# Two-layer network block with spatial mixing, state-space scan and gated feed-forward

A Trainium2 kernel in raw Bass, and a series of changes to it. Each change is traced through the code, then its result is given.

The weight matrices of `STAGES` are streamed as `TILES` tiles in the order of `ORDER`, through a ring of `RING` = 4 slots in `RAW`, `WHI` and `WLO`. SP loads a tile, ScalarE copies it to `WHI`, VectorE writes the remainder to `WLO`, and TensorE multiplies into two-bank accumulators in `PS`; `raw_in`, `hi_ready`, `lo_ready` and `split_used` order these steps. On ScalarE and VectorE, `section` handles one tile and advances `done[0]`, and `until` issues sections so that each engine stays ahead of the column it will take. Between sections the engines normalise, apply activations, add residuals and build the tables of the state-space layer, many of them in views that share memory at different times. Named semaphores order the engines, and `step` makes an engine wait for its own last result.

## The inputs

The reference program's inputs, by name, type and shape:

~~~text
x: float32 [1, 256, 2048]
p: float32 [2, 1, 256, 256]
norm_mix: float32 [2, 2048]
norm_ffn: float32 [2, 2048]
norm_ple: float32 [2, 2048]
norm_final: float32 [2048]
gm_w_in: float32 [1, 2048, 4096]
gm_ln_g: float32 [1, 2048]
gm_ln_b: float32 [1, 2048]
gm_w_s: float32 [1, 16, 128, 128]
gm_b_s: float32 [1, 16, 128]
gm_w_out: float32 [1, 2048, 2048]
s5_w_in: float32 [1, 2048, 2048]
s5_a_re: float32 [1, 128, 64]
s5_a_im: float32 [1, 128, 64]
s5_log_dt: float32 [1, 128]
s5_b_re: float32 [1, 128, 64, 16]
s5_b_im: float32 [1, 128, 64, 16]
s5_c_re: float32 [1, 128, 16, 64]
s5_c_im: float32 [1, 128, 16, 64]
s5_d: float32 [1, 2048]
s5_w_out: float32 [1, 2048, 4096]
ffn_w1: float32 [2, 2048, 5632]
ffn_w3: float32 [2, 2048, 5632]
ffn_w2: float32 [2, 5632, 2048]
ple_w_gate: float32 [2, 2048, 2048]
ple_w_proj: float32 [2, 256, 2048]
~~~

## The kernel

This version passes the check below. Parts that the changes do not touch are left out, as marked.

~~~python
import math
from contextlib import ExitStack
import concourse.bass as bass
from concourse import mybir
F32 = mybir.dt.float32
F32R = mybir.dt.float32r
I32 = mybir.dt.int32
ACT = mybir.ActivationFunctionType
ALU = mybir.AluOpType
AX = mybir.AxisListType
P = 128
TOK = 256
D = 2048
KB = D // P
DFF = 5632
NW = 512
QB = NW // P
NT = D // NW
TK = 2
RING = 4
PLE = 256
EPS = 1e-6
HEADS = 16
FA, FB = 6, 5
GROUPS = 128
CH = 16
ST = 64
T = 8
NC = TOK // T
PAIRS = GROUPS // 2
QP = 4
GB = 8
DUOS = KB // 2
DP = 2 * QP
STAGES = [("v", NT, 8), ("us", NT, 8), ("out0", NT, 8),
          ("up0a", 2 * FA, 8), ("dn0a", NT, 2 * FA), ("up0b", 2 * FB, 8), ("dn0b", NT, 2 * FB), ("gate0", NT, 9),
          ("win", NT, 8), ("out1", 2 * NT, 8),
          ("up1a", 2 * FA, 8), ("dn1a", NT, 2 * FA), ("up1b", 2 * FB, 8), ("dn1b", NT, 2 * FB), ("gate1", NT, 9)]
PROJ_AT = 4
EARLY = [(n, j) for js in ((0, 1, 2, 3), (4, 5)) for n in (0, 1) for j in js]
EARLY += [(2, j) for j in range(6)] + [(0, 6), (1, 6), (0, 7), (1, 7), (2, 6), (2, 7)]
def plan():
    order = []
    for name, cols, depth in STAGES:
        if name == "out1":
            order += [(name, n, j) for n, j in EARLY]
            order += [(name, n, j) for n in range(3, cols) for j in range(depth)]
        else:
            order += [(name, n, j) for n in range(cols) for j in range(depth)]
    return order
ORDER = plan()
TILES = len(ORDER)
INDEX = {key: t for t, key in enumerate(ORDER)}
DEPTH_OF = {name: depth for name, _, depth in STAGES}
def start(stage, n=0):
    return INDEX[stage, n, 0]
def end(stage, n):
    return INDEX[stage, n, DEPTH_OF[stage] - 1] + 1
def odd_up(stage, n):
    return stage[:2] == "up" and n % 2 == 1
def taken_by_dve(stage, n):
    return stage[:2] in ("dn",) or stage == "out0" or odd_up(stage, n)
COLUMNS = sorted(((end(s, n), s, n) for s, cols, _ in STAGES for n in range(cols)))
ACT_COUNT, Z_COUNT, X_COUNT = {}, {}, {}
for _, s_, n_ in COLUMNS:
    if not taken_by_dve(s_, n_):
        ACT_COUNT[s_, n_] = len(ACT_COUNT) + 1
    if s_ in ("us", "gate0", "gate1") or odd_up(s_, n_) or (s_ == "out1" and n_ % 2):
        Z_COUNT[s_, n_] = len(Z_COUNT) + 1
    if s_ in ("out0", "gate0", "gate1") or s_[:2] == "dn" or (s_ == "out1" and n_ % 2):
        X_COUNT[s_, n_] = len(X_COUNT) + 1
BANKS, OWNER = {}, {}
for s_, n_, j_ in ORDER:
    if j_ == 0:
        if (s_, n_) == ("out1", 2):
            BANKS[s_, n_] = 4
        else:
            c_ = len(OWNER)
            BANKS[s_, n_] = 2 * (c_ % 2)
            OWNER[c_] = (s_, n_)
TURN_OF = {key: c for c, key in OWNER.items()}
QUADS = [("x", n, n, 4 * n, 0, None, 4 + 2 * (n % 2)) for n in range(NT)]
def quads(stage, cols, block, row, after, per=1):
    for i, n in enumerate(cols):
        QUADS.append((stage, n, i, block + 4 * i, row, end(stage, n) + after, 4))
quads("us", range(NT), 16, None, 1)
quads("out0", range(NT), 0, 2, 1)
quads("up0a", range(1, 2 * FA, 2), 16, None, 1)
quads("up0b", range(1, 2 * FB, 2), 16, None, 1)
quads("dn0b", range(NT), 0, 4, 1)
quads("gate0", range(NT), 24, 1, 2)
quads("out1", range(1, 2 * NT, 2), 24, 3, 2)
quads("up1a", range(1, 2 * FA, 2), 0, None, 1)
quads("up1b", range(1, 2 * FB, 2), 0, None, 1)
quads("dn1b", range(NT), 24, 5, 1)
FIRST_Q = {}
for i_, q_ in enumerate(QUADS):
    FIRST_Q.setdefault(q_[0], i_)
AFTER = {q_[5]: i_ for i_, q_ in enumerate(QUADS) if q_[5] is not None}
VAL1 = FIRST_Q["out1"]
QUADS[VAL1] = QUADS[VAL1][:6] + (6,)
OPERAND = {"v": (0, "x"), "us": (0, "x"), "out0": (16, "us"), "up0a": (0, "out0"), "dn0a": (16, "up0a"),
           "up0b": (0, "out0"), "dn0b": (16, "up0b"), "gate0": (0, "dn0b"), "win": (24, "gate0"), "out1": (0, None),
           "up1a": (24, "out1"), "dn1a": (0, "up1a"), "up1b": (24, "out1"), "dn1b": (0, "up1b"), "gate1": (24, "dn1b")}
RMS = {"v": 0, "us": 0, "up0a": 1, "up0b": 1, "gate0": 2, "win": 3, "up1a": 4, "up1b": 4, "gate1": 5}
BUILD_A = [start("up0a", 2 * b) + 9 for b in range(FA)] + [start("dn0a", n) + 5 for n in range(NT)]
BUILD_A += [start("up0b", 2 * b) + 9 for b in range(FB)] + [start("dn0b") + 5]
BUILD_B = [t + 3 for t in BUILD_A]
CT_AT = [start("out0") + 12 + 4 * r for r in range(4)]
MIX_AT = [start("us", n) + 6 for n in range(NT)]
SET_AT = start("v", 1)
WT_AT = [start("v", 2) + 2, start("v", 2) + 6]
PT1_AT = start("up1a") + 5
W0 = start("win")
UT_AT = [W0 + 8 * n + 8 for n in range(NT)]
INTO_AT = [W0 + 8 * (d // 2) + 15 + d % 2 for d in range(DUOS)]
OUT_AT = [W0 + 8 * (d // 2) + 18 + 2 * (d % 2) for d in range(DUOS)]
DSET = [0, 1, 2, 0, 1, 0, 1, 0]
def set_before(d):
    return max((e for e in range(d) if DSET[e] == DSET[d]), default=None)
class Chain:
    def __init__(self, eng, sem):
        self.eng, self.sem, self.n = eng, sem, 0
    def __call__(self, ins):
        ins.then_inc(self.sem, 1)
        self.n += 1
        self.eng.wait_ge(self.sem, self.n)
def trunk(nc, x, p, norm_mix, norm_ffn, norm_ple, norm_final, gm_w_in, gm_ln_g, gm_ln_b, gm_w_s, gm_b_s,
# ... lines 129 to 131 left out
    with ctx:
        def sem(name):
            return ctx.enter_context(nc.semaphore(name))
        KBYTE = 1024
        ARENA = 207 * KBYTE
        base = (nc.sbuf_base + 63) // 64 * 64
        arena = ctx.enter_context(nc.sbuf_tensor("arena", [P, ARENA // 4], F32))
        top = [base]
        def place(name, shape, dt=F32, at=None):
            size = 4
            for s in shape[1:]:
                size *= s
            if at is None:
                at = top[0]
                top[0] += (size + 31) // 32 * 32
                assert top[0] <= base + ARENA, name
            return nc.alloc_sbuf_tensor_at(name, shape, dt, offset=at)
        X = place("X", [P, 2, D])
        op_at = top[0]
        OP = place("OP", [P, 40, 2 * TOK], F32R)
        RAW = place("RAW", [P, RING, TK * NW])
        WHI = place("WHI", [P, RING, TK * NW], F32R)
        WLO = place("WLO", [P, RING, TK * NW], F32R)
        s_at = top[0]
        S = place("S", [P, 2, NW])
        Z = place("Z", [P, 2, NW])
        pt_at = top[0]
        PT = place("PT", [P, 2, 2 * TOK], F32R)
        IDENT = place("IDENT", [P, P])
        VEC = place("VEC", [P, 8, KB])
        RC = place("RC", [P, 7, 2])
        ROOT = place("ROOT", [P, 2])
        MS = place("MS", [P, 2])
        MSQ = place("MSQ", [P, 2])
        RHO = place("RHO", [P, PAIRS])
        STAT = place("STAT", [P, 2, 4 * 6])
        MV = place("MV", [P, 2, 2])
        LNR = place("LNR", [P, 2, 1])
        EPSB = place("EPSB", [P, 1])
        BSC = place("BSC", [P, HEADS])
        MASKC = place("MASKC", [P, CH])
        HALF = place("HALF", [P, 2])
# ... lines 174 to 176 left out
        def f_view(name, shape, off, dt=F32):
            size = 4
            for s in shape[1:]:
                size *= s
            assert off * KBYTE + size <= 48 * KBYTE + 512, name
            return place(name, shape, dt, at=f_at + int(off * KBYTE))
        def op_view(name, shape, off, dt=F32):
            return place(name, shape, dt, at=op_at + int(off * KBYTE))
        WN = op_view("WN", [P, HEADS, P], 32)
        NAT = op_view("NAT", [P, P], 40)
        AN = op_view("AN", [PAIRS, 3, P], 41)
        LDN = op_view("LDN", [PAIRS, 2], 43)
        BS = op_view("BS", [HEADS, P], 43.5)
        PN = op_view("PN", [P, 2, PLE], 44)
        IOTA = op_view("IOTA", [P, 3, 32], 46)
        LG = op_view("LG", [P, 2, D], 64)
        V = f_view("V", [P, 2, D], 0)
        WT = f_view("WT", [P, HEADS, P], 16)
        LAMA = f_view("LAMA", [P, 2, PAIRS, T], 24)
        LAMD = f_view("LAMD", [P, 2, PAIRS, T], 28)
        PW = f_view("PW", [P, 18, PAIRS], 32)
        LP = f_view("LP", [P, 2, T + 1, PAIRS], 36.5)
        SCR = f_view("SCR", [P, 4, 4, PAIRS], 41.25)
        FAC = f_view("FAC", [P, 2, PAIRS], 46.5)
        TURN = f_view("TURN", [P, 2, PAIRS], 47)
        SA = f_view("SA", [P, 3, PAIRS], 47.5)
        PI = f_view("PI", [P, PAIRS], 48.25, I32)
        ROT = op_view("ROT", [P, 2, PAIRS, NC], 64)
        CN = f_view("CN", [P, 2, KB, ST], 0)
        CT = f_view("CT", [P, 2, PAIRS, CH], 8)
        RA = f_view("RA", [P, 2, PAIRS // 2, NC // 2], 32)
        RB = f_view("RB", [P, 2, PAIRS // 2, NC // 2], 36)
        ROTP = f_view("ROTP", [P, 5, 2, PAIRS], 42)
        QT = f_view("QT", [P, QP, 2, CH, T], 16)
        DT = f_view("DT", [P, QP, 2, CH, T], 20)
        QS = f_view("QS", [P, QP, 2, P], 32)
        EXP = f_view("EXP", [P, T, CH, T], 36)
        TA = f_view("TA", [P, QP, CH, T], 40)
        TB = f_view("TB", [P, QP, CH, T], 42)
        BBAR = f_view("BBAR", [P, 2, QP, CH], 44)
        BB = f_view("BB", [P, 2, QP, 2 * CH], 44.5)
        DG = f_view("DG", [P, CH, T], 45.5)
        BRAW = f_view("BRAW", [P, 2, QP, CH], 46)
        TQ = [f_view(f"TQ{i}", [P, 2, QP, 2, P], 8 * i) for i in range(2)]
        TD = [f_view(f"TD{i}", [P, 2, QP, 2, P], 16 + 8 * i) for i in range(2)] + [op_view("TD2", [P, 2, QP, 2, P], 8)]
        TKK = [f_view(f"TK{i}", [P, 2, GB, P], 32 + 8 * i) for i in range(2)] + [op_view("TK2", [P, 2, GB, P], 16)]
        TE = [op_view(f"TE{i}", [P, 2, DP, NC], 32 + 2 * i) for i in range(2)]
        CA = op_view("CA", [P, 2, DP * NC], 36)
        CB = op_view("CB", [P, 2, DP * NC], 38)
        CV = op_view("CV", [P, 2, DP * NC], 40)
        SD = [op_view(f"SD{i}", [P, 2, DP, NC], 42 + 2 * i) for i in range(2)]
        RT = [op_view(f"RT{i}", [P, DP, NC], 46 + i) for i in range(2)]
        UC = place("UC", [P, QB, T, NC], at=pt_at)
        UP = [op_view(f"UP{i}", [P, QB, GB, NC], 24 + 4 * i) for i in range(2)]
        YP = place("YP", [P, DP, 2, NC], at=s_at)
        YG = place("YG", [P, 2, T, NC], at=s_at + 2 * KBYTE)
        VAL = f_view("VAL", [P, 2, NW], 0)
        GF = f_view("GF", [P, D], 0)
        ON = f_view("ON", [P, 2, D], 8)
        PS = ctx.enter_context(nc.psum_tensor("PS", [P, 8, NW], F32))
        tabq = nc.dram_tensor("tabq", (KB, P, QP * 2 * P), F32).ap()
        tabd = nc.dram_tensor("tabd", (KB, P, QP * 2 * P), F32).ap()
        tabk = nc.dram_tensor("tabk", (KB, P, T * P), F32).ap()
        tabe = nc.dram_tensor("tabe", (2, P, PAIRS * NC), F32).ap()
        ud = nc.dram_tensor("ud", (NT, QB, P, T * NC), F32).ap()
        yd = nc.dram_tensor("yd", (DUOS, 2 * GB, CH, T, NC), F32).ap()
        raw_in = [sem(f"raw_in{s}") for s in range(RING)]
        hi_ready = sem("hi_ready")
        lo_ready = sem("lo_ready")
        split_used = sem("split_used")
        act_took = sem("act_took")
        z_ready = sem("z_ready")
        x_ready = sem("x_ready")
# ... lines 250 to 325 left out
        def acc(stage, n):
            b = BANKS[stage, n]
            return PS[:, b:b + 2, :]
# ... lines 329 to 349 left out
        def _(sp):
            done = [0]
            def load():
                t = done[0]
                w, k, col = weight_of(*ORDER[t])
                if t >= RING:
                    sp.wait_ge(lo_ready, t - (RING - 1))
                sp.dma_start(RAW[:, t % RING, :].rearrange("p (k n) -> p k n", k=TK),
                             w.rearrange("(k p) n -> p k n", p=P)[:, k:k + TK, col:col + NW]).then_inc(raw_in[t % RING], 16)
                done[0] += 1
            def loads_to(t):
                while done[0] <= min(t, TILES - 1):
                    load()
            def load_x(n):
                sp.dma_start(X[:, :, NW * n:NW * n + NW],
                             x[0].rearrange("(h p) d -> p h d", p=P)[:, :, NW * n:NW * n + NW]).then_inc(x_in[n], 16)
# ... lines 366 to 372 left out
            load_x(3)
            loads_to(start("out0") + 7)
            sp.wait_ge(mixed, NT)
            for ri, cw in enumerate((s5_c_re, s5_c_im)):
                sp.dma_start(CN[:, ri, :, :], cw[0].rearrange("(b g) c s -> (g c) b s", g=GB)).then_inc(c_in, 16)
            def load_b(b):
                if b:
                    sp.wait_ge(b_used, b)
                for ri, bw in enumerate((s5_b_re, s5_b_im)):
                    sp.dma_start(BRAW[:, ri, :, :], bw[0].rearrange("(q g) s c -> (g s) q c", g=2)[:, QP * b:QP * b + QP, :]
                                 ).then_inc(b_in, 16)
            loads_to(start("out0") + 12)
            load_b(0)
            for i in range(4):
                loads_to(start("up0a") + 8 + 2 * i)
                if i == 0:
                    sp.wait_ge(rot_ready, 1)
                ri, half = i // 2, i % 2
                size = PAIRS // 2 * NC
                sp.dma_start(tabe[ri, :, size * half:size * half + size],
                             ROT[:, ri, PAIRS // 2 * half:PAIRS // 2 * (half + 1), :].rearrange("p q k -> p (q k)")
                             ).then_inc(rot_out, 16)
            for b in range(KB):
                loads_to(BUILD_A[b] + 6)
                if b + 1 < KB:
                    load_b(b + 1)
                loads_to(BUILD_A[b] + 10)
                sp.wait_ge(qs_ready, b + 1)
                sp.dma_start(tabq[b], QS[:, :, :, :].rearrange("p q r n -> p (q r n)")).then_inc(q_out, 16)
                sp.wait_ge(d_ready, b + 1)
                sp.dma_start(tabd[b], DT[:, :, :, :, :].rearrange("p q r c j -> p (q r c j)")).then_inc(d_out, 16)
                loads_to(BUILD_B[b] + 11)
                sp.wait_ge(exp_ready, b + 1)
                sp.dma_start(tabk[b], EXP[:, :, :, :].rearrange("p j c i -> p (j c i)")).then_inc(k_out, 16)
            def duo(table, d):
                return table[2 * d:2 * d + 2].rearrange("b p n -> p b n")
            def load_tq(d):
                if d >= 2:
                    sp.wait_ge(in_done, d - 1)
                sp.dma_start(TQ[d % 2][:, :, :, :, :].rearrange("p b q r n -> p b (q r n)"), duo(tabq, d)).then_inc(tq_in[d % 2], 16)
            def load_te(d):
                if d >= 2:
                    sp.wait_ge(sd_ready, d - 1)
                sp.dma_start(TE[d % 2][:, :, :, :].rearrange("p r q k -> p r (q k)"),
                             tabe.rearrange("r p n -> p r n")[:, :, DP * NC * d:DP * NC * (d + 1)]).then_inc(te_in[d % 2], 16)
            def load_td(d):
                if set_before(d) is not None:
                    sp.wait_ge(out_of, set_before(d) + 1)
                sp.dma_start(TD[DSET[d]][:, :, :, :, :].rearrange("p b q r n -> p b (q r n)"), duo(tabd, d)).then_inc(td_in[DSET[d]], 16)
            def load_tk(d):
                sp.dma_start(TKK[DSET[d]][:, :, :, :].rearrange("p b g n -> p (b g) n"),
                             tabk[2 * d:2 * d + 2].rearrange("b (g c) (j n) -> (c j) (b g) n", g=GB, j=T)).then_inc(td_in[DSET[d]], 16)
            g0 = start("gate0")
            loads_to(g0 + 10)
            sp.wait_ge(split_used, end("dn0b", NT - 1))
            sp.wait_ge(rot_out, 16 * 4)
            sp.wait_ge(q_out, 16 * KB)
            sp.wait_ge(d_out, 16 * KB)
            sp.wait_ge(k_out, 16 * KB)
            load_tq(0)
            loads_to(g0 + 12)
            load_te(0)
            loads_to(g0 + 14)
            load_td(0)
            loads_to(g0 + 18)
            load_tk(0)
            loads_to(g0 + 21)
            load_tq(1)
            loads_to(g0 + 23)
            load_te(1)
            loads_to(g0 + 26)
            load_td(1)
            loads_to(g0 + 29)
            load_tk(1)
            loads_to(W0 + 9)
            sp.wait_ge(split_used, W0)
            load_td(2)
            loads_to(W0 + 12)
            load_tk(2)
            def store_u(n):
                sp.wait_ge(uc_ready, n + 1)
                sp.dma_start(ud[n].rearrange("m p n -> p m n"), UC[:, :, :, :].rearrange("p m j k -> p m (j k)")).then_inc(ud_in, 16)
            def spread_u(n, h):
                sp.wait_ge(ud_in, 16 * (n + 1))
                if n >= 2:
                    sp.wait_ge(out_of, 2 * n - 2)
                sp.dma_start(UP[n % 2][:, 2 * h:2 * h + 2, :, :].rearrange("p m g k -> p (m g) k"),
                             ud[n, 2 * h:2 * h + 2].rearrange("m (g c) (j k) -> (c j) (m g) k", g=GB, j=T)).then_inc(up_in[h], 16)
            def store_y(d):
                sp.wait_ge(yp_ready, d + 1)
                sp.dma_start(yd[d].rearrange("g c i k -> (c i) g k"), YP[:, :, :, :].rearrange("p q g k -> p (q g) k")).then_inc(yd_in, 16)
            def gather_y(d):
                sp.wait_ge(yd_in, 16 * (d + 1))
                if d:
                    sp.wait_ge(y_ready, d)
                sp.dma_start(YG[:, :, :, :].rearrange("p b i k -> p b (i k)"),
                             yd[d].rearrange("(b g) c i k -> (g c) b (i k)", b=2)).then_inc(yg_in, 16)
            for g in range(13, 62):
                loads_to(W0 + g)
                for n in range(NT):
                    if g == 8 * n + 18:
# ... lines 474 to 482 left out
                for d in range(3, DUOS):
                    if g == OUT_AT[set_before(d)] - W0 + 9:
                        load_td(d)
                    if g == OUT_AT[set_before(d)] - W0 + 10:
                        load_tk(d)
                for d in range(DUOS):
                    if g == OUT_AT[d] - W0 + 9:
                        store_y(d)
                    if g == OUT_AT[d] - W0 + 10:
                        gather_y(d)
            loads_to(start("up1a") + 4)
            sp.dma_start(PN[:, :, :], p[1, 0].rearrange("(h p) d -> p h d", p=P)).then_inc(p1_in, 16)
            loads_to(start("gate1") + 4)
            sp.dma_start(GF[:, :], norm_final.unsqueeze(0).to_broadcast([P, D])).then_inc(g_in, 16)
            loads_to(TILES)
            rows = lambda th: out[0, P * th:P * th + P, :]
            sp.wait_ge(on_v, 1)
# ... lines 500 to 506 left out
        def _(pool):
            step = Chain(pool, pool_chain)
            G_ = nc.gpsimd
# ... lines 510 to 607 left out
            def decay(d):
                G_.tensor_copy(RT[d % 2][:, :, 1:NC],
                               RHO[:, DP * d:DP * d + DP].unsqueeze(2).to_broadcast([P, DP, NC - 1])).then_inc(rt_ready, 1)
# ... lines 611 to 625 left out
        def _(act):
            A_ = nc.scalar
            done = [0]
            def section():
                t = done[0]
                done[0] += 1
                if t >= TILES:
                    return
                act.wait_ge(raw_in[t % RING], 16 * (t // RING + 1))
                if t >= RING:
                    act.wait_ge(split_used, t - (RING - 1))
                A_.activation(WHI[:, t % RING, :], RAW[:, t % RING, :], ACT.Copy).then_inc(hi_ready, 1)
            def until(t):
                while done[0] < t + RING - 1:
                    section()
# ... lines 641 to 653 left out
            def quad_of(stage, n, hook):
                q = FIRST_Q[stage] + n
                until(QUADS[q][5] + 1)
                high(q)
            def take(stage, n, dst, func, scaled=True):
                if scaled:
                    act.wait_ge(rc_ready, RMS[stage] + 1)
                act.wait_ge(split_used, end(stage, n))
                for th in range(2):
                    if scaled:
                        last = A_.activation(dst(th), acc(stage, n)[:, th, :], func, scale=RC[:, RMS[stage], th:th + 1])
                    else:
                        last = A_.activation(dst(th), acc(stage, n)[:, th, :], func)
                last.then_inc(act_took, 1)
            in_s = lambda th: S[:, th, :]
            in_z = lambda th: Z[:, th, :]
            def root(i):
                act.wait_ge(ms_ready, i + 1)
                A_.activation(ROOT[:, :], MS[:, :], ACT.Sqrt, bias=EPSB[:, 0:1]).then_inc(root_ready, 1)
# ... lines 673 to 719 left out
            def turn_c(r):
                until(CT_AT[r] + 1)
                act.wait_ge(ct_done, r + 1)
                for ri in range(2):
                    last = A_.activation(CT[:, ri, 4 * QP * r:4 * QP * (r + 1), :].rearrange("p q c -> p (q c)"),
                                         PS[:, 6, 256 * ri:256 * ri + 256], ACT.Copy, scale=(-1.0 if ri else 1.0))
                last.then_inc(ct_ready, 1)
# ... lines 727 to 737 left out
            def tables(b):
# ... lines 739 to 750 left out
                last.then_inc(exp_ready, 1)
            def ups(stage, pairs, first_block=None):
                for i in range(pairs):
                    if i:
# ... lines 755 to 762 left out
            def downs(stage, i):
                for n in range(NT):
                    quad_of(stage, n, 1)
                until(end(stage, NT - 1) + 4)
                root(i)
            def gates(stage, i, last=True):
                for n in range(NT):
                    until(end(stage, n))
                    take(stage, n, in_s, ACT.Sigmoid)
                    if last:
                        quad_of(stage, n, 2)
                if last:
                    until(end(stage, NT - 1) + 5)
                    root(i)
# ... lines 777 to 784 left out
            def take_y(d):
                act.wait_ge(out_of, d + 1)
                if d:
                    act.wait_ge(yd_in, 16 * d)
                for g in range(2):
                    last = A_.activation(YP[:, :, g, :], PS[:, 6 + g, 0:DP * NC].rearrange("p (q k) -> p q k", k=NC),
                                         ACT.Gelu_apprx_tanh)
                last.then_inc(yp_ready, 1)
            def y_high(d):
                act.wait_ge(yg_in, 16 * (d + 1))
                A_.activation(OP[:, 2 * d:2 * d + 2, 0:TOK].rearrange("p b (k i) -> p b k i", i=T),
                              YG[:, :, :, :].rearrange("p b i k -> p b k i"), ACT.Copy).then_inc(y_hi, 1)
# ... lines 797 to 838 left out
        def _(dve):
            step = Chain(dve, dve_chain)
            V_ = nc.vector
            done = [0]
            def section():
                t = done[0]
                done[0] += 1
                if t >= TILES:
                    return
                dve.wait_ge(hi_ready, t + 1)
                V_.tensor_tensor(WLO[:, t % RING, :], RAW[:, t % RING, :], WHI[:, t % RING, :].bitcast(F32),
                                 ALU.subtract).then_inc(lo_ready, 1)
            def until(t):
                while done[0] < t + RING - 1:
                    section()
# ... lines 854 to 869 left out
            def quad_of(stage, n, hook):
                q = FIRST_Q[stage] + n
                until(QUADS[q][5] + 2)
                low(q)
            def stats(n, src):
                for th in range(2):
                    last = V_.bn_stats(STAT[:, th, 6 * n:6 * n + 6], src[:, th, NW * n:NW * n + NW])
                step(last)
            def moments():
                V_.bn_aggr(MV[:, 0, :], STAT[:, 0, :])
                step(V_.bn_aggr(MV[:, 1, :], STAT[:, 1, :]))
                step(V_.tensor_tensor(MSQ[:, :], MV[:, :, 0], MV[:, :, 0], ALU.mult))
                V_.tensor_tensor(MS[:, :], MSQ[:, :], MV[:, :, 1], ALU.add).then_inc(ms_ready, 1)
            def reciprocal(i):
                dve.wait_ge(root_ready, i + 1)
                V_.reciprocal(RC[:, i, :], ROOT[:, :]).then_inc(rc_ready, 1)
# ... lines 886 to 894 left out
            for g in range(2):
                V_.memset(HALF[ST * g:ST * g + ST, g:g + 1], 1.0)
                V_.memset(HALF[ST * g:ST * g + ST, 1 - g:2 - g], 0.0)
            dve.wait_ge(vec_ready, 1)
            low(0)
            section()
            low(1)
            section()
            section()
            low(2)
            section()
            low(3)
            for n in range(NT):
                dve.wait_ge(x_in[n], 16)
                stats(n, X)
                if n == 1:
                    until(1)
            moments()
            dve.wait_ge(ident_ready, 1)
            V_.tensor_reduce(MASKC[:, :], IDENT[:, :].rearrange("p (a c) -> p c a", c=CH), AX.X, ALU.add)
            dve.wait_ge(s5_in, 64)
            V_.tensor_copy(AN[:, 2, :].rearrange("q (g s) -> q g s", g=2),
                           LDN[:, :].unsqueeze(2).to_broadcast([PAIRS, 2, ST])).then_inc(ldt_spread, 1)
            until(3)
            reciprocal(0)
            stats_of_v = [0]
            def v_stats(n):
                dve.wait_ge(act_took, ACT_COUNT["v", n])
                stats(n, V)
            def pause():
                section()
                if stats_of_v[0] < NT - 1 and done[0] >= end("v", stats_of_v[0]) + RING:
                    v_stats(stats_of_v[0])
                    stats_of_v[0] += 1
            def pause_until(t):
                while done[0] < t + RING - 1:
                    pause()
            pause_until(SET_AT + 2)
            dve.wait_ge(pt_hi, 1)
            V_.tensor_tensor(PT[:, :, TOK:2 * TOK], PS[:, 7, :].rearrange("p (k t) -> p k t", t=TOK),
                             PT[:, :, 0:TOK].bitcast(F32), ALU.subtract).then_inc(pt_ready, 1)
            dve.wait_ge(p_ready, 1)
            W = lambda i: PW[:, i, :]
            LOG2E, MAGIC = 1.4426950408889634, 12582912.0
            def tt(o, a, b, op):
                step(V_.tensor_tensor(o, a, b, op))
            def ts(o, a, s1, s2, op0, op1):
                step(V_.tensor_scalar(o, a, s1, s2, op0, op1))
            def stt(o, a, s, b, op0, op1):
                step(V_.scalar_tensor_tensor(o, a, s, b, op0, op1))
            def exponential(dst, src, minus_one):
                c, k, r, q = W(10), W(11), W(12), W(13)
                ts(c, src, -88.5, 89.0, ALU.max, ALU.min)
                ts(k, c, LOG2E, MAGIC, ALU.mult, ALU.add)
                ts(k, k, MAGIC, -127.0, ALU.subtract, ALU.max)
                stt(r, k, -0.693359375, c, ALU.mult, ALU.add)
                stt(r, k, 2.12194440e-4, r, ALU.mult, ALU.add)
                pause()
                ts(q, r, 1.0 / math.factorial(8), 0.0, ALU.mult, ALU.add)
                for n in range(7, 0, -1):
                    stt(q, q, 1.0 / math.factorial(n), r, ALU.add, ALU.mult)
                pause()
                ts(PI[:, :], k, 127.0, 8388608.0, ALU.add, ALU.mult)
                two_k = PI[:, :].bitcast(F32)
                tt(q, q, two_k, ALU.mult)
                if minus_one:
                    ts(c, two_k, -1.0, 0.0, ALU.add, ALU.add)
                    tt(dst, q, c, ALU.add)
                else:
                    tt(dst, q, two_k, ALU.add)
            a_re, a_im, dt = SA[:, 0, :], SA[:, 1, :], SA[:, 2, :]
            exponential(dt, dt, False)
            tt(W(0), a_re, dt, ALU.mult)
            pause()
            tt(W(2), a_im, dt, ALU.mult)
            ts(W(3), W(2), 0.5 / math.pi, MAGIC, ALU.mult, ALU.add)
            ts(W(3), W(3), MAGIC, 0.0, ALU.subtract, ALU.add)
            stt(W(2), W(3), -6.28125, W(2), ALU.mult, ALU.add)
            stt(W(2), W(3), -0.00193500518798828125, W(2), ALU.mult, ALU.add)
            stt(W(2), W(3), -3.0199159819567521e-7, W(2), ALU.mult, ALU.add)
            ts(W(8), W(2), 0.5, 0.0, ALU.mult, ALU.add)
            stt(W(9), W(8), -1.0, W(8), ALU.mult, ALU.max)
            V_.tensor_scalar(W(9), W(9), -1.0, math.pi / 2, ALU.mult, ALU.add).then_inc(angle_ready, 1)
            exponential(W(1), W(0), True)
            pause_until(WT_AT[0] + 2)
            dve.wait_ge(sine_ready, 1)
            sn, cm1, im, re, r1 = W(2), W(3), W(4), W(5), W(6)
            tt(sn, W(8), W(9), ALU.mult)
            ts(sn, sn, 2.0, 0.0, ALU.mult, ALU.add)
            tt(cm1, W(8), W(8), ALU.mult)
            ts(cm1, cm1, -2.0, 0.0, ALU.mult, ALU.add)
            ts(r1, W(1), 1.0, 0.0, ALU.add, ALU.add)
            tt(im, r1, sn, ALU.mult)
            ts(re, cm1, 1.0, 0.0, ALU.add, ALU.add)
            ts(W(14), re, 1.0, 0.0, ALU.mult, ALU.add)
            ts(W(15), sn, 1.0, 0.0, ALU.mult, ALU.add)
            pause()
            tt(re, re, W(1), ALU.mult)
            tt(re, re, cm1, ALU.add)
            ts(LP[:, 0, 1, :], re, 1.0, 0.0, ALU.add, ALU.add)
            ts(LP[:, 1, 1, :], im, 1.0, 0.0, ALU.mult, ALU.add)
            pause()
            tt(W(7), a_re, a_re, ALU.mult)
            tt(W(8), a_im, a_im, ALU.mult)
# ... lines 999 to 1003 left out
            tt(FAC[:, 0, :], W(8), W(7), ALU.mult)
            pause()
            tt(W(8), im, a_re, ALU.mult)
            tt(W(9), re, a_im, ALU.mult)
            tt(W(8), W(8), W(9), ALU.subtract)
            tt(FAC[:, 1, :], W(8), W(7), ALU.mult)
            pause()
            tt(W(7), r1, r1, ALU.mult)
            tt(W(8), W(7), W(7), ALU.mult)
            tt(RHO[:, :], W(8), W(8), ALU.mult)
            def product(out_re, out_im, x_re, x_im, y_re, y_im, sc):
                V_.tensor_tensor(sc[0], x_re, y_re, ALU.mult)
                V_.tensor_tensor(sc[1], x_im, y_im, ALU.mult)
                V_.tensor_tensor(sc[2], x_re, y_im, ALU.mult)
                tt(sc[3], x_im, y_re, ALU.mult)
                V_.tensor_tensor(out_re, sc[0], sc[1], ALU.subtract)
                tt(out_im, sc[2], sc[3], ALU.add)
            for n in (1, 2, 4):
                pause()
                last = lambda ri: LP[:, ri, n:n + 1, :].to_broadcast([P, n, PAIRS])
                product(LP[:, 0, n + 1:2 * n + 1, :], LP[:, 1, n + 1:2 * n + 1, :],
                        LP[:, 0, 1:n + 1, :], LP[:, 1, 1:n + 1, :], last(0), last(1), [SCR[:, i, 0:n, :] for i in range(4)])
            pause()
            sc = [W(10), W(11), W(12), W(13)]
            product(W(16), W(17), W(14), W(15), W(14), W(15), sc)
            product(W(14), W(15), W(16), W(17), W(16), W(17), sc)
            product(TURN[:, 0, :], TURN[:, 1, :], W(14), W(15), W(14), W(15), sc)
            V_.memset(W(16), 0.0).then_inc(params_ready, 1)
            pause_until(end("v", NT - 1) + 1)
            v_stats(NT - 1)
            V_.bn_aggr(MV[:, 0, :], STAT[:, 0, :])
            V_.bn_aggr(MV[:, 1, :], STAT[:, 1, :]).then_inc(ln_var, 1)
            section()
            dve.wait_ge(ln_root, 1)
            step(V_.reciprocal(LNR[:, :, :], LNR[:, :, :]))
            dve.wait_ge(ln_var, 1)
            for n in range(NT):
                f = slice(NW * n, NW * n + NW)
                for th in range(2):
                    last = V_.tensor_scalar(V[:, th, f], V[:, th, f], MV[:, th, 0:1], LNR[:, th, :], ALU.subtract, ALU.mult)
                last.then_inc(v_norm, 1)
                if n % 2:
                    section()
            for n in range(NT):
                if n:
                    quad_of("us", n - 1, 1)
                until(end("us", n))
                dve.wait_ge(act_took, ACT_COUNT["us", n])
                dve.wait_ge(mixed, n + 1)
                for th in range(2):
# ... lines 1054 to 1060 left out
            def add_acc(stage, n):
                until(end(stage, n))
                dve.wait_ge(split_used, end(stage, n))
                xq = X[:, :, NW * n:NW * n + NW]
                V_.tensor_tensor(xq, xq, acc(stage, n), ALU.add).then_inc(x_ready, 1)
            def residuals(stage, i):
                for n in range(NT):
                    add_acc(stage, n)
                    section()
                    dve.wait_ge(x_ready, X_COUNT[stage, n])
                    stats(n, X)
                    quad_of(stage, n, 1)
                moments()
# ... lines 1074 to 1076 left out
            def ups(stage, pairs):
                i_rms = RMS[stage]
                dve.wait_ge(rc_ready, i_rms + 1)
                for i in range(pairs):
# ... lines 1081 to 1083 left out
                    until(end(stage, n))
                    dve.wait_ge(act_took, ACT_COUNT[stage, n - 1])
                    dve.wait_ge(split_used, end(stage, n))
                    for th in range(2):
# ... lines 1088 to 1091 left out
            def gated(stage, n, other):
                dve.wait_ge(act_took, ACT_COUNT[stage, n])
                V_.tensor_tensor(Z[:, :, :], S[:, :, :], other, ALU.mult).then_inc(z_ready, 1)
                dve.wait_ge(z_ready, Z_COUNT[stage, n])
# ... lines 1096 to 1101 left out
            def gates(stage, i):
                for n in range(NT):
                    until(end(stage, n))
                    gated(stage, n, PS[:, 6:8, :])
                    quad_of(stage, n, 2)
                moments()
                until(end(stage, NT - 1) + 7)
                reciprocal(i)
# ... lines 1110 to 1115 left out
            def u_chunks(n):
                dve.wait_ge(ut_done, n + 1)
                if n:
                    dve.wait_ge(ud_in, 16 * n)
                V_.tensor_copy(UC[:, :, :, :], PS[:, 6:8, :].rearrange("p b (h t) -> p (b h) t", h=2).rearrange(
                    "p m (k j) -> p m j k", j=T)).then_inc(uc_ready, 1)
            def scan(d):
# ... lines 1123 to 1140 left out
                if d >= 2:
                    dve.wait_ge(out_of, d - 1)
                part = lambda x_, ri: x_[:, ri, :].rearrange("p (q k) -> p q k", k=NC)[:, :, 0:NC - 1]
                V_.tensor_tensor(SD[d % 2][:, 0, :, 1:NC], part(CV, 0), part(CA, 1), ALU.subtract)
                V_.tensor_tensor(SD[d % 2][:, 1, :, 1:NC], part(CV, 1), part(CA, 0), ALU.add).then_inc(sd_ready, 1)
                dve.wait_ge(sd_ready, d + 1)
            def y_low(d):
                dve.wait_ge(y_hi, d + 1)
                V_.tensor_tensor(OP[:, 2 * d:2 * d + 2, TOK:2 * TOK].rearrange("p b (k i) -> p b k i", i=T),
                                 YG[:, :, :, :].rearrange("p b i k -> p b k i"),
                                 OP[:, 2 * d:2 * d + 2, 0:TOK].bitcast(F32).rearrange("p b (k i) -> p b k i", i=T),
                                 ALU.subtract).then_inc(y_ready, 1)
# ... lines 1153 to 1188 left out
            dve.wait_ge(xg_ready, NT - 1)
            V_.tensor_scalar(ON[:, 0, 0:3 * NW], ON[:, 0, 0:3 * NW], RC[:, 6, 0:1], None, ALU.mult).then_inc(on_v, 1)
            f = slice(3 * NW, D)
            for th in range(2):
# ... lines 1193 to 1195 left out
        def _(pe):
            T_ = nc.tensor
# ... lines 1198 to 1210 left out
            def OP_of(k):
                return PT[:, k - 100, :] if k >= 100 else OP[:, k, :]
# ... lines 1213 to 1233 left out
            def free(stage, n):
# ... lines 1235 to 1238 left out
                if not taken_by_dve(s, m):
                    pe.wait_ge(act_took, ACT_COUNT[s, m])
                elif odd_up(s, m):
                    pe.wait_ge(z_ready, Z_COUNT[s, m])
                else:
                    pe.wait_ge(x_ready, X_COUNT[s, m])
            def set_up():
                pe.wait_ge(operand_ready, 8)
                pe.wait_ge(s5_in, 64)
                pe.wait_ge(ldt_spread, 1)
                for i in range(3):
                    T_.transpose(PS[:, 6, PAIRS * i:PAIRS * i + PAIRS], AN[:, i, :], IDENT[0:PAIRS, 0:PAIRS])
                T_.transpose(PS[:, 6, 3 * PAIRS:3 * PAIRS + HEADS], BS[:, :], IDENT[0:HEADS, 0:HEADS]).then_inc(set_done, 1)
            def turn_p(layer):
                pe.wait_ge(p1_in if layer else p_in, 16)
                if layer:
                    pe.wait_ge(operand_ready, 2 * (VAL1 + 1))
                for f in range(2):
                    for th in range(2):
                        at = TOK * f + P * th
                        last = T_.transpose(PS[:, 7, at:at + P], PN[:, th, P * f:P * f + P], IDENT[:, :])
                last.then_inc(p_turned, 1)
# ... lines 1261 to 1305 left out
            def taps(b):
                pe.wait_ge(d_ready, b + 1)
                pe.wait_ge(qs_ready, b + 1)
                T_.matmul(PS[:, 6, 0:P], IDENT[:, :], DG[:, :, :].rearrange("p c j -> p (c j)"), start=True, stop=False)
                for k in range(QP):
                    for ri in range(2):
                        last = T_.matmul(PS[32 * k:32 * k + 32, 6, 0:P], BB[:, ri, k, :],
                                         DT[:, k, ri, :, :].rearrange("p c j -> p (c j)"), start=False, stop=(ri == 1))
                last.then_inc(taps_done, 1)
            def hooks(t):
                if t in AFTER:
                    turn(AFTER[t])
            def column(stage, n, other=None):
                depth = DEPTH_OF[stage]
                block_, source = OPERAND[stage]
# ... lines 1321 to 1345 left out
            def prologue(t):
                if t in (0, 1, 3):
                    turn({0: 1, 1: 2, 3: 3}[t])
# ... lines 1349 to 1367 left out
            def build(t):
                for b in range(KB):
                    if t == BUILD_A[b]:
                        turn_tables(b)
                    if t == BUILD_B[b]:
                        taps(b)
            for stage, cols in (("up0a", 2 * FA), ("dn0a", NT), ("up0b", 2 * FB), ("dn0b", NT)):
                for n in range(cols):
                    column(stage, n, build)
            pe.wait_ge(exp_ready, KB)
            for n in range(NT):
                column("gate0", n)
            def turn_u(n):
                pe.wait_ge(act_took, ACT_COUNT["win", n])
                if n == 0:
                    pe.wait_ge(z_ready, Z_COUNT["gate0", NT - 1])
                else:
                    pe.wait_ge(yp_ready, 2 * n - 2)
# ... lines 1386 to 1404 left out
            def out_of_states(d):
                n, i, tab = d // 2, d % 2, DSET[d]
                pe.wait_ge(td_in[tab], 32 * (DSET[:d].count(tab) + 1))
                pe.wait_ge(sd_ready, d + 1)
                if d:
# ... lines 1410 to 1417 left out
                for bl in range(2):
                    for q in range(QP):
                        for ri in range(2):
                            for g in range(2):
                                at = NC * (QP * bl + q)
                                half = slice(ST * g, ST * g + ST)
                                last = T_.matmul(PS[:, 6 + g, at:at + NC], TD[tab][half, bl, q, ri, :], SD[i][half, ri, QP * bl + q, :],
                                                 start=False, stop=(ri == 1), skip_group_check=True)
                last.then_inc(out_of, 1)
            for t in range(W0, INDEX["out1", 2, 7] + 1):
                stage, n, j = ORDER[t]
# ... lines 1429 to 1432 left out
                if n == 0 and stage == "win":
                    pe.wait_ge(operand_ready, 2 * FIRST_Q["gate0"] + j + 1)
                if n == 0 and stage == "out1":
                    pe.wait_ge(y_ready, j + 1)
# ... lines 1437 to 1453 left out
            def second_p(t):
                if t == PT1_AT:
                    turn_p(1)
# ... lines 1457 to 1459 left out
INPUTS = ["x", "p", "norm_mix", "norm_ffn", "norm_ple", "norm_final", "gm_w_in", "gm_ln_g", "gm_ln_b", "gm_w_s", "gm_b_s",
          "gm_w_out", "s5_w_in", "s5_a_re", "s5_a_im", "s5_log_dt", "s5_b_re", "s5_b_im", "s5_c_re", "s5_c_im", "s5_d",
          "s5_w_out", "ffn_w1", "ffn_w3", "ffn_w2", "ple_w_gate", "ple_w_proj"]
def kernel(**inputs):
# ... lines 1464 to 1468 left out
    for name in INPUTS:
        a = np.ascontiguousarray(inputs[name])
        arrays[f"in_{name}"] = a
        args.append(nc.dram_tensor(f"in_{name}", a.shape, mybir.dt.from_np(a.dtype), kind="ExternalInput").ap())
    args.append(nc.dram_tensor("out", (1, TOK, D), F32, kind="ExternalOutput").ap())
# ... lines 1474 to 1476 left out
~~~

## The check

Each version is built for the chip and then run in the instruction-level simulator with its race detector on. The run must end, and the outputs must be finite and agree with the reference within bounds. A version can fail by a data race (a PSUM bank conflict among them), a semaphore race, a deadlock, NaN or inf, wrong values, a read of memory that it has not written, or a refusal by the build. The simulator fills memory that was never written with NaN and refuses most reads of bytes that still belong to an earlier tile.

## Change 1, to the kernel above

~~~diff
--- before.py
+++ after.py
@@ -415,9 +415,14 @@
                     sp.wait_ge(sd_ready, d - 1)
                 sp.dma_start(TE[d % 2][:, :, :, :].rearrange("p r q k -> p r (q k)"),
                              tabe.rearrange("r p n -> p r n")[:, :, DP * NC * d:DP * NC * (d + 1)]).then_inc(te_in[d % 2], 16)
+            def wait_for_set(d):
+                for e in range(d):
+                    if DSET[e] == DSET[d]:
+                        before = e
+                if DSET[d] in DSET[:d]:
+                    sp.wait_ge(out_of, before + 1)
             def load_td(d):
-                if set_before(d) is not None:
-                    sp.wait_ge(out_of, set_before(d) + 1)
+                wait_for_set(d)
                 sp.dma_start(TD[DSET[d]][:, :, :, :, :].rearrange("p b q r n -> p b (q r n)"), duo(tabd, d)).then_inc(td_in[DSET[d]], 16)
             def load_tk(d):
                 sp.dma_start(TKK[DSET[d]][:, :, :, :].rearrange("p b g n -> p (b g) n"),
@@ -444,6 +449,8 @@
             load_td(1)
             loads_to(g0 + 29)
             load_tk(1)
+            loads_to(g0 + 35)
+            sp.wait_ge(act_took, ACT_COUNT["gate0", 2])
             loads_to(W0 + 9)
             sp.wait_ge(split_used, W0)
             load_td(2)
~~~

The change puts the `out_of` wait of `load_td` into a helper, `wait_for_set`, and makes SP load to `g0 + 35` and wait on `act_took` before `loads_to(W0 + 9)`. Two things are to be checked: whether ScalarE can take column 2 of `gate0` with only the tiles through `g0 + 35` loaded, and whether `wait_for_set` waits for the latest earlier duo that used the same `TD` and `TKK` set.

`STAGES` puts `gate0` at tiles 360 to 395, nine to a column, so column 2 is tiles 378 to 386 and `end("gate0", 2)` is 387. ScalarE calls `until(387)`, which stops with `done[0]` at 390; it needs raw tiles through 389, and `take` then needs `split_used` at 387. `loads_to(g0 + 35)` reaches tile 395, whose load needs `lo_ready` at 392 and so the split of tile 391. VectorE stops at 390 too before `gated`, and issues tiles 390 and 391 only behind the `act_took` wait at its head. `gated` waits for the very `act_took` count that SP asks for, so that count stands when SP arrives, and column 2 needs no later load.

`DSET` is `[0, 1, 2, 0, 1, 0, 1, 0]`. The loop in `wait_for_set` runs upward and keeps the last match: `before` is 0, 1, 3, 4, 5 for duos 3 to 7, giving `out_of` counts 1, 2, 4, 5, 6, the same as `set_before(d) + 1`. Duos 0 to 2 have no match, and `before` is not read. `load_tk` still follows `load_td` on SP.

Verdict: it passes the check.

Result: the version passed the check.

## Change 2, to the kernel above

~~~diff
--- before.py
+++ after.py
@@ -917,19 +917,7 @@
                            LDN[:, :].unsqueeze(2).to_broadcast([PAIRS, 2, ST])).then_inc(ldt_spread, 1)
             until(3)
             reciprocal(0)
-            stats_of_v = [0]
-            def v_stats(n):
-                dve.wait_ge(act_took, ACT_COUNT["v", n])
-                stats(n, V)
-            def pause():
-                section()
-                if stats_of_v[0] < NT - 1 and done[0] >= end("v", stats_of_v[0]) + RING:
-                    v_stats(stats_of_v[0])
-                    stats_of_v[0] += 1
-            def pause_until(t):
-                while done[0] < t + RING - 1:
-                    pause()
-            pause_until(SET_AT + 2)
+            until(SET_AT + 2)
             dve.wait_ge(pt_hi, 1)
             V_.tensor_tensor(PT[:, :, TOK:2 * TOK], PS[:, 7, :].rearrange("p (k t) -> p k t", t=TOK),
                              PT[:, :, 0:TOK].bitcast(F32), ALU.subtract).then_inc(pt_ready, 1)
@@ -942,6 +930,14 @@
                 step(V_.tensor_scalar(o, a, s1, s2, op0, op1))
             def stt(o, a, s, b, op0, op1):
                 step(V_.scalar_tensor_tensor(o, a, s, b, op0, op1))
+            def v_stats(n):
+                dve.wait_ge(act_took, ACT_COUNT["v", n])
+                stats(n, V)
+            def pause():
+                section()
+                for n in range(NT - 1):
+                    if done[0] == end("v", n) + RING:
+                        v_stats(n)
             def exponential(dst, src, minus_one):
                 c, k, r, q = W(10), W(11), W(12), W(13)
                 ts(c, src, -88.5, 89.0, ALU.max, ALU.min)
@@ -976,7 +972,7 @@
             stt(W(9), W(8), -1.0, W(8), ALU.mult, ALU.max)
             V_.tensor_scalar(W(9), W(9), -1.0, math.pi / 2, ALU.mult, ALU.add).then_inc(angle_ready, 1)
             exponential(W(1), W(0), True)
-            pause_until(WT_AT[0] + 2)
+            until(WT_AT[0] + 2)
             dve.wait_ge(sine_ready, 1)
             sn, cm1, im, re, r1 = W(2), W(3), W(4), W(5), W(6)
             tt(sn, W(8), W(9), ALU.mult)
@@ -1029,7 +1025,8 @@
             product(W(14), W(15), W(16), W(17), W(16), W(17), sc)
             product(TURN[:, 0, :], TURN[:, 1, :], W(14), W(15), W(14), W(15), sc)
             V_.memset(W(16), 0.0).then_inc(params_ready, 1)
-            pause_until(end("v", NT - 1) + 1)
+            while done[0] < end("v", NT - 1) + RING:
+                pause()
             v_stats(NT - 1)
             V_.bn_aggr(MV[:, 0, :], STAT[:, 0, :])
             V_.bn_aggr(MV[:, 1, :], STAT[:, 1, :]).then_inc(ln_var, 1)
~~~

The change drops the `stats_of_v` counter, redefines `pause` to call `v_stats(n)` when `done[0]` equals `end("v", n) + RING`, and replaces `pause_until` by `until` twice and by a loop once. Two things are to be checked: whether the final loop leaves `done[0]` where `pause_until` left it, and whether `done[0]` takes each of those values inside a `pause()` call.

The new final loop runs `while done[0] < end("v", NT - 1) + RING`, which is 32 + 4 = 36. `pause_until(end("v", NT - 1) + 1)` ran to 33 + 4 - 1 = 36. Both leave `done[0]` at 36, so the number of sections is unchanged there.

The test in `pause` needs `done[0]` to be exactly 12, 20 or 28 just after a `section()` that `pause` itself issued. `SET_AT` is 8, so `until(SET_AT + 2)` drives the count to 13 by bare sections, before any `pause()`. The value 12 is passed there, and `v_stats(0)` is never issued. The two calls of `exponential` make two pauses each and one stands between them: 13 becomes 18. `WT_AT[0]` is 18, so `until(WT_AT[0] + 2)` goes from 18 to 23 by bare sections and skips 20, and `v_stats(1)` is never issued.

`STAT` is not empty in those columns: `stats(n, X)` filled all four earlier for the norm of `X`. `bn_aggr` therefore combines columns 0 and 1 of `X` with later columns of `V`, without NaN, and `V` is normalised by a wrong mean and variance.

Verdict: it gives wrong values.

Result: the version gave wrong values.

~~~text
output 0 (1, 256, 2048): relative error 4.569e-01 (under 2e-2 is asked for); farthest at (0, 205, 1968): 16.118755340576172 for -61.20071029663086
~~~

## Change 3, to the kernel above

~~~diff
--- before.py
+++ after.py
@@ -942,6 +942,14 @@
                 step(V_.tensor_scalar(o, a, s1, s2, op0, op1))
             def stt(o, a, s, b, op0, op1):
                 step(V_.scalar_tensor_tensor(o, a, s, b, op0, op1))
+            def v_stats(n):
+                dve.wait_ge(act_took, ACT_COUNT["v", n])
+                stats(n, V)
+            def pause():
+                section()
+                for n in range(NT - 1):
+                    if done[0] == end("v", n) + RING:
+                        v_stats(n)
             def exponential(dst, src, minus_one):
                 c, k, r, q = W(10), W(11), W(12), W(13)
                 ts(c, src, -88.5, 89.0, ALU.max, ALU.min)
~~~

The change defines `v_stats` and `pause` a second time after `stt`, with a test for `done[0]` equal to `end("v", n) + RING` in place of the `stats_of_v` counter. Two things are to be checked: whether column 0 of `V` has its statistics before `pause` is rebound, and whether `done[0]` reaches the values for columns 1 and 2 inside `pause()`, including calls made through `pause_until`.

`pause_until(SET_AT + 2)` stands ahead of the new definitions and runs the first `pause`, taking `done[0]` to 8 + 2 + 4 - 1 = 13. On the way it reaches `end("v", 0) + RING` = 12 with `stats_of_v[0]` at 0, so `v_stats(0)` is issued there. The next threshold is 20, so no other column is taken before the rebinding.

Both definitions of `pause` belong to the same enclosing function, and `pause_until` looks the name up when it runs, so its later calls use the new body. From 13, `exponential` pauses twice, one `pause()` follows, and the second `exponential` pauses twice: 18. `pause_until(WT_AT[0] + 2)` goes on to 23 one pause at a time and meets 20 on the way, where `v_stats(1)` is issued.

After that every section printed through `pause_until(end("v", NT - 1) + 1)`, which ends at 36, is issued by `pause`. Each call adds one, so 28 is met once and `v_stats(2)` is issued. The explicit `v_stats(NT - 1)` fills column 3, and `bn_aggr` reads four columns of `V`.

Verdict: it passes the check.

Result: the version passed the check.

## Change 4, on top of change 3

~~~diff
--- before.py
+++ after.py
@@ -984,7 +984,7 @@
             stt(W(9), W(8), -1.0, W(8), ALU.mult, ALU.max)
             V_.tensor_scalar(W(9), W(9), -1.0, math.pi / 2, ALU.mult, ALU.add).then_inc(angle_ready, 1)
             exponential(W(1), W(0), True)
-            pause_until(WT_AT[0] + 2)
+            until(WT_AT[0] + 2)
             dve.wait_ge(sine_ready, 1)
             sn, cm1, im, re, r1 = W(2), W(3), W(4), W(5), W(6)
             tt(sn, W(8), W(9), ALU.mult)
~~~

The change replaces `pause_until(WT_AT[0] + 2)` by `until(WT_AT[0] + 2)` ahead of the `sine_ready` wait, so the sections issued there no longer go through `pause`. Two things are to be checked: whether `done[0]` stands at the same count when the `sine_ready` wait is issued, and whether `STAT` holds the statistics of every column of `V` when `bn_aggr` reads it.

`WT_AT[0]` is `start("v", 2) + 2` = 18. Both `until` and `pause_until` loop while `done[0] < t + RING - 1`, here 20 + 3 = 23, and both advance by one `section()` per turn. `done[0]` is 23 at the `sine_ready` wait either way, and the tile splits are issued in the same order.

The statistics are another matter. In the version it starts from, the `pause` in force after `stt` issues `v_stats(n)` only when `done[0]` equals `end("v", n) + RING`, which is 20 for column 1. The count is 13 after `pause_until(SET_AT + 2)`; two pauses in each `exponential` and one between them bring it to 18. The new `until` then steps through 19, 20, 21, 22 and 23 with bare sections. No `pause()` sees 20, and later calls start above it, so `v_stats(1)` is never issued.

`STAT[:, th, 6:12]` still holds what `stats(1, X)` wrote for the norm of `X`. `bn_aggr` reads these finite numbers as column 1 of `V`, so `MV` and then `LNR` are wrong, and the normalised `V` carries the error into the mix.

Verdict: it gives wrong values.

Result: the version gave wrong values.

~~~text
output 0 (1, 256, 2048): relative error 2.820e-01 (under 2e-2 is asked for); farthest at (0, 53, 1410): -82.6491928100586 for -4.209927082061768
~~~

## Change 5, to the kernel above

~~~diff
--- before.py
+++ after.py
@@ -1029,7 +1029,8 @@
             product(W(14), W(15), W(16), W(17), W(16), W(17), sc)
             product(TURN[:, 0, :], TURN[:, 1, :], W(14), W(15), W(14), W(15), sc)
             V_.memset(W(16), 0.0).then_inc(params_ready, 1)
-            pause_until(end("v", NT - 1) + 1)
+            while done[0] < end("v", NT - 1) + RING:
+                pause()
             v_stats(NT - 1)
             V_.bn_aggr(MV[:, 0, :], STAT[:, 0, :])
             V_.bn_aggr(MV[:, 1, :], STAT[:, 1, :]).then_inc(ln_var, 1)
~~~

The change replaces `pause_until(end("v", NT - 1) + 1)` by a loop that calls `pause()` while `done[0]` is below `end("v", NT - 1) + RING`. Two things are to be checked: whether the loop issues the same number of sections as the call it replaces, and whether `v_stats` has run once for each column before `NT - 1` when the loop ends.

`end("v", NT - 1)` is 32, since `v` has four columns of eight tiles. `pause_until(33)` loops while `done[0] < 33 + RING - 1`, and with `RING` = 4 the bound is 36. The new loop's bound is 32 + 4 = 36. Each body is one `pause()`, and each `pause()` issues one `section()`. Both start from the same count and stop at 36, so the splits of tiles through 35 are issued ahead of `v_stats(NT - 1)` in either form.

The `pause` in force keeps the counter `stats_of_v` and tests `done[0] >= end("v", stats_of_v[0]) + RING`. The thresholds are 12, 20 and 28 for columns 0, 1 and 2. `pause_until(SET_AT + 2)` runs to 13 and takes column 0; `pause_until(WT_AT[0] + 2)` runs to 23 and takes column 1. The count passes 28 before the loop ends at 36, which takes column 2. The counter is then 3, and `stats_of_v[0] < NT - 1` blocks a second call for any column. `v_stats(NT - 1)` fills the fourth, so `bn_aggr` reads `STAT` with all four columns of `V`.

Verdict: it passes the check.

Result: the version passed the check.
